# A change to a kernel

A Trainium2 kernel in raw Bass. Each change is traced through the code before it is run; then its result is given, and at the end why.

## The inputs

From the reference program:

~~~python
D_MODEL = 1024
BATCH = 1
SEQ = 256
DEPTH = 2
PLE_DIM = 256
ROPE_THETA = 500000.0
NORM_EPS = 1e-6
Q_BLOCK = 128
DA_HEADS = 4
DA_DQK = 64
DA_DV = 2 * DA_DQK
DA_ROT = DA_DQK // 4
SSD_HEADS = 8
SSD_HEADDIM = 64
SSD_DINNER = SSD_HEADS * SSD_HEADDIM
SSD_GROUPS = 2
SSD_DSTATE = 128
SSD_CONV = 4
SSD_CHUNK = 128
SSD_CONV_DIM = SSD_DINNER + 2 * SSD_GROUPS * SSD_DSTATE
GLA_HEADS = 4
GLA_DK = 64
GLA_DV = 128
GLA_GATE_RANK = 16
GLA_GATE_NORMALIZER = 16.0
GLA_CHUNK = 64
DA_WIDTH = DA_HEADS * DA_DV
GLA_WIDTH = GLA_HEADS * GLA_DV
MIX_WIDTH = DA_WIDTH + SSD_DINNER + GLA_WIDTH
D_FF = -(-8 * D_MODEL // (3 * 256)) * 256
IN_SIZES = (
    DA_HEADS * 2 * DA_DQK,
    DA_HEADS * 2 * DA_DQK,
    DA_WIDTH,
    SSD_DINNER,
    SSD_CONV_DIM,
    SSD_HEADS,
    GLA_HEADS * GLA_DK,
    GLA_HEADS * GLA_DK,
    GLA_WIDTH,
    GLA_WIDTH,
    GLA_GATE_RANK,
)
IN_COLS = sum(IN_SIZES)
IN_SPLITS = tuple(int(v) for v in np.cumsum(IN_SIZES)[:-1])
DEPTH_2 = 1
def setup_inputs(seed=0):
    out = dict(first_inputs(seed))
    for name, value in second_inputs(seed + 1).items():
        if name != "x":
            out[name + "_2"] = value
    return out
def setup_inputs(seed=0):
    import zlib
    import numpy as np
    out = dict(_drawn_inputs(seed))
    spreads = {}
    factors = {'da_q_norm': 3.383,
     'da_k_norm': 4.221,
     'da_lambda_q1': 2.843,
     'da_sub_norm': 3.709,
     'ssd_norm': 2.718,
     'gla_b_gate': 5.251,
     'gla_norm': 3.696,
     'norm1_g_2': 3.499,
     'hg_lower_bounds_2': 3.283,
     'hg_norm_g_2': 5.91,
     'conv_b_2': 3.985,
     'lru_b_r_2': 8.0,
     'lru_b_i_2': 7.051,
     'norm2_g_2': 3.295,
     'b_group_2': 4.441,
     'b_router_2': 5.323,
     'final_g_2': 2.818}
    for name, (base, spread) in spreads.items():
        noise = np.random.default_rng([zlib.crc32(name.encode()), seed]).standard_normal(out[name].shape)
        drawn = base * np.exp(spread * noise) if base else spread * noise
        out[name] = __import__('jax').numpy.asarray(drawn.astype(out[name].dtype))
    for name, factor in factors.items():
        out[name] = (out[name] * factor).astype(out[name].dtype)
    return out
~~~

## The kernel

This version passes the check below. Parts that the changes do not touch are left out, as marked.

~~~python
import math
from contextlib import ExitStack
import concourse.bass as bass
from concourse import mybir
import numpy as np
F32 = mybir.dt.float32
I32 = mybir.dt.int32
U32 = mybir.dt.uint32
ACT = mybir.ActivationFunctionType
ALU = mybir.AluOpType
AX = mybir.AxisListType
P = 128
D = 1024
KD = D // P
SEQ = 256
NT = SEQ // P
# ... lines 17 to 19 left out
NB = 3
# ... lines 21 to 30 left out
NM = 16
NTOK = NM + SEQ
# ... lines 33 to 36 left out
DE = 512
KE = DE // P
SL = 32
TILE_COLS = NT * SL
SLOTS2 = 2 * TILE_COLS
SLOTS4 = 4 * TILE_COLS
PAIRS = NE // 2
NXS = 11
# ... lines 45 to 50 stand in the diff
              + [(PAIRS - 1, 4), (PAIRS - 1, 5)])
LOAD_AT = {load: i for i, load in enumerate(LOAD_ORDER)}
LEVELS = [64, 32, 16, 8, 4, 2, 1]
LAYER_TILES = [
    ("n1", 4), ("q", 2), ("k", 2), ("lr", 1), ("qkT0", 2), ("dt", 1), ("gk", 1), ("xbc0", 2), ("qkT1", 2), ("sc0", 4),
# ... lines 56 to 78 left out
    for layer in range(DEPTH):
# ... lines 80 to 92 left out
TILE, N_TILES = number_tiles()
# ... lines 94 to 96 left out
CP2 = dict(n1=0, lb=8, cw=16, cb=48, br=56, bi=64, lam=72)
# ... lines 98 to 111 left out
    T = lambda name: TILE[name, layer]
# ... lines 113 to 165 left out
def program(nc, d, out):
    LOADS = first_loads(d, 0) + first_loads(d, 1) + second_loads(d)
    n, freed = 0, []
    for _, by in LOADS:
# ... lines 170 to 174 left out
    N_LOADS = len(LOADS)
    assert len(first_loads(d, 0)) == LAYER_CHUNKS
    full_at, filled = [], [0] * NB
    for c, (parts, _) in enumerate(LOADS):
        filled[c % NB] += 16 * len(parts)
        full_at.append(filled[c % NB])
    with ExitStack() as ctx:
# ... lines 182 to 184 left out
        def sem(name):
            if name not in sems:
                sems[name] = ctx.enter_context(nc.semaphore(name))
            return sems[name]
# ... lines 189 to 193 left out
        xn = sb("xn", [P, NT, D])
# ... lines 195 to 201 left out
        ident = sb("ident", [P, P])
# ... lines 203 to 223 left out
        st2 = sb("st2", [P, 64])
# ... lines 225 to 340 left out
        merge_slot = arena[:, (NTOK + CONV - 1 + SEQ) * KD:(NTOK + CONV - 1 + SEQ) * KD + SLOT]
        c = Carve((NTOK + CONV - 1 + SEQ) * KD + SLOT)
        unit_slot, result_slot = c.take(SLOT), c.take(SLOT)
        yE = c.take(D)
        split_part = c.take(2 * DE)
# ... lines 346 to 350 left out
        hidE = bc[:, NBC2:NBC2 + DE]
        silE = mflat[:, 512:1024]
        hidT = mflat[:, 0:512].rearrange("p (k n) -> p k n", k=KE)
        xsE = [v.rearrange("p (k n) -> p k n", k=KD) for v in (mflat[:, 1024:3072], rows_late[:, :])]
        last_hidT = mflat[:, 1024:1536].rearrange("p (k n) -> p k n", k=KE)
        late_pickT = mflat[:, 1536:1536 + P]
        squares = [silE, hidE, mflat[:, 0:512], mflat[:, 1024:1536]]
        gate = bc[:, NBC2 + DE:NBC2 + DE + 64].rearrange("p (t n) -> p t n", t=NT)
        rank = bc[:, NBC2 + DE + 64:NBC2 + DE + 128].rearrange("p (t n) -> p t n", t=NT)
        chosen = s8[:, 22:24, :]
        logits = bc[:, NBC2 + DE + 128:NBC2 + DE + 200].rearrange("p (t e) -> p t e", t=NT)
# ... lines 362 to 372 left out
        expert_slot = [extra_slot[:, :], first_slot, early_slot, ring_slots[0], unit_slot, result_slot, merge_slot,
                       ring_slots[1], ring_slots[2], None, turned_rows[:, 0:SLOT]]
        SPLIT = expert_slot.index(None)
        fin = ring_slots[2][:, 0:D]
        def weight_piece(at, q):
            if at == SPLIT:
                first_q, _, v = [part for part in split_slot if part[0] <= q < part[0] + part[1]][0]
                return v[:, DE * (q - first_q):DE * (q - first_q) + DE]
            return expert_slot[at][:, DE * q:DE * q + DE]
        landings, landed_at = [0] * NXS, []
        for i in range(len(LOAD_ORDER)):
            parts = 1
            if i % NXS == SPLIT:
                parts = len(split_slot)
            elif NXS <= i < NXS + len(REFILL_PARTS):
                parts = REFILL_PARTS[i - NXS]
            elif i >= len(LOAD_ORDER) - 4:
                parts = 0
            landings[i % NXS] += parts
            landed_at.append(landings[i % NXS])
        assert len(expert_slot) == NXS
# ... lines 394 to 399 left out
        def slot(ch, k, n, off=0):
            return ring[:, ch % NB, off:off + k * n].rearrange("p (k n) -> p k n", k=k)
# ... lines 402 to 404 left out
            def next(self, name, by=1):
                self.seen[name] = self.seen.get(name, 0) + by
                return self.seen[name]
        def psum_full(tile):
            return sem(f"psum_full{tile % NPS}")
# ... lines 410 to 413 left out
        def chunk_full(ch):
            return sem(f"chunk_full{ch % NB}")
# ... lines 416 to 418 left out
        def down_blocks(ch, pairs):
            v = slot(ch, 2 * pairs, D).rearrange("p (a l) n -> p a l n", l=2)
            return lambda l, j: v[:, :, l, 512 * j:512 * j + 512]
        def unit_blocks(c, first):
            if c < 3:
                return lambda i, l: slot(first + c, KD, 512)[:, 4 * l:4 * l + 4, 256 * i:256 * i + 256].rearrange("p k (m n) -> p m k n", m=2)
            o = 512 * (c - 3)
            return lambda i, l: slot(first + 4 + l, 4, D)[:, :, o + 256 * i:o + 256 * i + 256].rearrange("p k (m n) -> p m k n", m=2)
# ... lines 427 to 447 left out
        def layer_rows(eng, layer, done, keys=ROW_KEYS):
            for name, key in keys:
                if layer == 0 and name == "lq1":
                    eng.wait_ge(chunk_full(1), full_at[1])
# ... lines 452 to 457 left out
        def _(sp):
# ... lines 459 to 461 left out
            wsrc = [wg, wg, wu, wu, wd, wd]
            def expert_load(at, c6, pair):
                if isinstance(pair, int):
                    v = wsrc[c6][2 * pair + c6 % 2]
                else:
                    v = wsrc[c6][bass.ds(pair * 2 + c6 % 2, 1)].rearrange("e p n -> (e p) n")
                sp.dma_start(expert_slot[at], v).then_inc(sem(f"expert_chunk{at}"), 16)
            def split_load(i, parts):
                n, c6 = LOAD_ORDER[i]
                for q, pieces, v in parts:
                    sp.dma_start(v, wsrc[c6][2 * n + c6 % 2][:, DE * q:DE * q + DE * pieces]).then_inc(sem(f"expert_chunk{SPLIT}"), 16)
            def load(i):
                n, c6 = LOAD_ORDER[i]
                if i % NXS == SPLIT:
                    split_load(i, split_slot)
                else:
                    expert_load(i % NXS, c6, n)
            def refill(first, parts_read):
                parts = REFILL_PARTS[first]
                width = SLOT // parts
                for part in range(parts):
                    if part < parts - 1:
                        parts_read += 1
                        sp.wait_ge(sem("early_parts_read"), parts_read)
                    else:
                        chunk_used(*LOAD_ORDER[first])
                    for at in (first, first + 1):
                        n, c6 = LOAD_ORDER[NXS + at]
# ... lines 490 to 496 stand in the diff
            sp.dma_start(slot(0, 4, 512, 2048), q_weights[:, 4:8, :]).then_inc(chunk_full(0), 16)
            for ch, (parts, _) in enumerate(LOADS):
                if ch == 0:
                    continue
                if ch == N_LOADS - 9:
                    load(0)
                if ch == N_LOADS - 2:
                    sp.wait_ge(sem("lru_ready"), 1)
                    sp.wait_ge(psum_full(TILE["u7", 2] + 3), fills(TILE["u7", 2] + 3))
                    load(1)
                    load(2)
                if ch >= NB:
                    kind, at = freed[ch - NB]
                    if kind == "used":
# ... lines 511 to 516 stand in the diff
                        dst = dst[:, :, part[0][0]:part[0][1]]
                    sp.dma_start(dst, src).then_inc(sem(f"chunk_full{ch % NB}"), 16)
            def chunk_used(n, c6):
                if c6 < 2:
                    sp.wait_ge(sem("gate_full"), n + 1)
                elif c6 < 4:
                    sp.wait_ge(sem("up_full"), n + 1)
                else:
                    sp.wait_ge(sem("y_full"), n * 2 + 2)
            def ring_free(q):
                kind, at = freed[N_LOADS - NB + q]
                if kind == "used":
                    sp.wait_ge(sem("chunks_used"), at)
                else:
                    sp.wait_ge(psum_full(at), fills(at))
            ring_free(0)
            load(3)
            sp.wait_ge(psum_full(TILE["u7", 4] + 3), fills(TILE["u7", 4] + 3))
            load(4)
            sp.wait_ge(sem("merged_ready"), 4)
# ... lines 537 to 542 left out
            sp.wait_ge(sem("m2_ready"), 4)
            split_load(SPLIT, split_slot[2:])
            sp.wait_ge(psum_full(ROUTE_TILE[1]), fills(ROUTE_TILE[1]))
# ... lines 546 to 549 left out
            for i in range(NXS + len(REFILL_PARTS), 6 * PAIRS - 8):
                chunk_used(*LOAD_ORDER[i - NXS])
                load(i)
            def in_parts(n, c6, parts, landed):
                for e in range(2):
                    chunk_used(*LOAD_ORDER[LOAD_AT[n, c6 + e] - NXS])
                width = SLOT // parts
                for part in range(parts):
                    for e in range(2):
                        at = LOAD_AT[n, c6 + e] % NXS
                        sp.dma_start(expert_slot[at][:, width * part:width * part + width],
                                     wsrc[c6 + e][2 * n + e][:, width * part:width * part + width]).then_inc(sem(landed(part, at)), 16)
# ... lines 562 to 568 stand in the diff
            n_passes = sp.value_load(passes[0:1, 0:1], min_val=1, max_val=MAX_PASSES)
            with sp.If(n_passes > 1):
                sp.wait_ge(sem("y_full"), 2 * PAIRS)
                with sp.Fori(1, n_passes) as turn:
                    with sp.Fori(0, PAIRS) as i:
                        n = turn * PAIRS + i
                        for c6 in range(6):
# ... lines 576 to 587 stand in the diff
            g.memset(ident[:, :], 0.0).then_inc(sem("g_zero"), 1)
            g.memset(ones[:, :], 1.0).then_inc(sem("g_zero"), 1)
            g.memset(neg[:, :], 0.0).then_inc(sem("g_zero"), 1)
            g.memset(tri64[:, :], 0.0).then_inc(sem("g_zero"), 1)
            g.memset(gw2[:, :, :], 0.0).then_inc(sem("rows_zero"), 1)
# ... lines 593 to 597 left out
            g.affine_select(out=ident[:, :], in_=ident[:, :], compare_op=ALU.not_equal, fill=1.0, base=0,
                            pattern=[[-1, P]], channel_multiplier=1).then_inc(sem("masks"), 1)
            g.affine_select(out=tri[:, :], in_=ones[:, :], compare_op=ALU.is_ge, fill=0.0, base=0,
                            pattern=[[1, P]], channel_multiplier=-1).then_inc(sem("masks"), 1)
            g.affine_select(out=tri64[:, :], in_=tri64[:, :], compare_op=ALU.is_ge, fill=0.0, base=0,
                            pattern=[[1, P]], channel_multiplier=-1).then_inc(sem("masks"), 1)
            g.affine_select(out=neg[:, :], in_=neg[:, :], compare_op=ALU.is_ge, fill=-1e30, base=0,
                            pattern=[[-1, P]], channel_multiplier=1).then_inc(sem("masks"), 1)
# ... lines 606 to 611 left out
            def rsqrt(cols, at=0):
                g.wait_ge(sem("power_asked"), n.next("power_asked"))
                g.tensor_tensor(st2[:, at:at + cols], st1[:, at:at + cols], mhalf[:, 0:cols], ALU.pow).then_inc(sem("power_done"), 1)
# ... lines 615 to 618 left out
            for layer in range(DEPTH):
# ... lines 620 to 622 left out
                else:
                    g.wait_ge(sem("xn_ready"), NT)
# ... lines 625 to 644 left out
        def _(pe):
            n = Counts()
            mm = nc.tensor.matmul
            def claim(tile):
                if tile >= NPS:
                    pe.wait_ge(psum_free(tile - NPS), fills(tile - NPS))
# ... lines 651 to 658 stand in the diff
                    b = claim(tile + t)
                    for k in range(KD):
                        if ahead is not None and k % 4 == 0:
                            ahead(k // 4)
                        ins = mm(b[:, :], xT[:, k, t0 + P * t:t0 + P * t + P], w[:, k, :], start=(k == 0), stop=(k == KD - 1))
                    ins.then_inc(psum_full(tile + t), 1)
            def channels_out(tile, ch, n0, nt, per, parts=range(4)):
                pe.wait_ge(chunk_full(ch), full_at[ch])
                w = slot(ch, KD, 512)
                for m in parts:
# ... lines 669 to 675 left out
            def transposes(tile, src, cols, q=P):
                b = claim(tile)
                for j, at in enumerate(cols):
                    ins = nc.tensor.transpose(b[:, q * j:q * j + q], src[0:q, at:at + P], ident[0:q, 0:q])
                ins.then_inc(psum_full(tile), 1)
            def turn(tile, src, t, ready):
                pe.wait_ge(sem(ready), n.next(ready))
                for half in range(2):
                    transposes(tile + 2 * t + half, src[:, t, :], [512 * half + P * j for j in range(4)])
# ... lines 685 to 687 left out
            def rows_out(tile, ch, k_chunks, lhs, apart, first_rows=None, lhs_tile=None, ahead={}):
# ... lines 689 to 692 left out
                for k, turns in order:
                    c_ = ch + k // 4
                    if k % 4 == 0 and 0 in turns:
                        pe.wait_ge(chunk_full(c_), full_at[c_])
                    if lhs_tile is not None and 0 in turns and k >= k_chunks - NPS:
                        pe.wait_ge(psum_free(lhs_tile + k), fills(lhs_tile + k))
                    if k in ahead and 0 in turns:
                        ahead[k]()
                    if first_rows is not None and turns == (1,) and k == last:
                        first_rows()
                    w = slot(c_, min(4, k_chunks - (k - k % 4)), D)
                    for t in turns:
# ... lines 705 to 709 left out
                    if k % 4 == 3 and k != last and 1 in turns:
# ... lines 711 to 722 left out
            pe.wait_ge(sem("masks"), 4)
            b = claim(TILE["cp"])
            nc.tensor.transpose(b[:, 0:KD], prow1[0:KD, :], ident[0:KD, 0:KD]).then_inc(psum_full(TILE["cp"]), 1)
            def first_ahead(half):
                half_turned(TILE["n1", 0], 0, half)
                if half:
# ... lines 729 to 741 stand in the diff
                        tile = TILE["cp_rest"] + i
                        b = claim(tile)
                        nc.tensor.transpose(b[:, 0:r], src[0:r, :], ident[0:r, 0:r]).then_inc(psum_full(tile), 1)
                tokens_out(T("q"), ch, [1], ahead=lambda half: half_turned(T("n1"), 1, half))
                tokens_out(T("k"), ch + 1, [1])
                pe.wait_ge(chunk_full(ch + 2), full_at[ch + 2])
                b = claim(T("lr"))
                w = slot(ch + 2, KD, 24)
                for k in range(KD):
                    q = 32 * (k % 4)
                    ins = mm(b[q:q + 24, 0:SEQ], w[:, k, :], xT[:, k, NM:NTOK], start=(k < 4), stop=(k >= 4), skip_group_check=True)
# ... lines 753 to 772 left out
                channels_out(T("xbc0"), ch + 3, NM, SEQ, 2, range(2))
# ... lines 774 to 788 left out
                channels_out(T("xbc0"), ch + 3, NM, SEQ, 2, range(2, 4))
                qk_turn(1)
                scores(0)
                channels_out(T("xbc1"), ch + 4, NM, SEQ, 2)
                scores(1)
                channels_out(T("gqk"), ch + 5, NM, SEQ, 2)
                pe.wait_ge(sem("conv_ready"), n.next("conv_ready"))
                for i in range(3):
                    tile = T("xbT") + i
                    b = claim(tile)
                    for j in range(4 if i < 2 else 2):
                        src = cx[:, j, P * i:P * i + P] if i < 2 else cx[:, 4 + j, 0:P]
                        ins = nc.tensor.transpose(b[:, P * j:P * j + P], src, ident[:, :])
                    ins.then_inc(psum_full(tile), 1)
                tokens_out(T("gv"), ch + 6, [0])
                pe.wait_ge(sem("gla_ready"), n.next("gla_ready"))
                b = claim(T("keT"))
                for t in range(NT):
                    for j in range(2):
                        o = P * (2 * t + j)
                        ins = nc.tensor.transpose(b[:, o:o + P], ke[:, j, P * t:P * t + P], ident[:, :])
                ins.then_inc(psum_full(T("keT")), 1)
                tokens_out(T("gv"), ch + 6, [1])
# ... lines 812 to 870 left out
                tokens_out(T("v"), ch + 7)
# ... lines 872 to 930 left out
                pe.wait_ge(chunk_full(ch), full_at[ch])
                out(0, "p2", "p1")
                mix_turned("ssdT")
                pe.wait_ge(chunk_full(ch + 1), full_at[ch + 1])
# ... lines 935 to 944 left out
                pe.wait_ge(chunk_full(ch + 2), full_at[ch + 2])
# ... lines 946 to 988 left out
                pe.wait_ge(chunk_full(ch), full_at[ch])
# ... lines 990 to 994 left out
                pe.wait_ge(chunk_full(ch + 1), full_at[ch + 1])
# ... lines 996 to 1000 left out
                for c_ in range(1, FFN_CHUNKS):
                    if c_ >= 2:
                        pe.wait_ge(chunk_full(ch + c_), full_at[ch + c_])
# ... lines 1004 to 1023 left out
                for j in range(DOWN_CHUNKS - 2):
                    pe.wait_ge(chunk_full(ch + j), full_at[ch + j])
# ... lines 1026 to 1033 left out
                for j in range(DOWN_CHUNKS - 2, DOWN_CHUNKS):
                    pe.wait_ge(chunk_full(ch + j), full_at[ch + j])
# ... lines 1036 to 1055 left out
                for c in range(2):
                    pe.wait_ge(chunk_full(ch + c), full_at[ch + c])
# ... lines 1058 to 1079 left out
            pe.wait_ge(chunk_full(ch), full_at[ch])
# ... lines 1081 to 1088 left out
            def lx_out(i):
                c_ = ch + 2 + i // 2
                pe.wait_ge(chunk_full(c_), full_at[c_])
# ... lines 1092 to 1098 left out
            def rows_of(name, i, c_):
                pe.wait_ge(chunk_full(c_), full_at[c_])
# ... lines 1101 to 1159 left out
            def unit_out(u):
                uc = unit_chunk[u]
                pe.wait_ge(chunk_full(uc), full_at[uc])
# ... lines 1163 to 1186 left out
            pe.wait_ge(chunk_full(r), full_at[r])
# ... lines 1188 to 1215 left out
            for c in range(3):
                pe.wait_ge(chunk_full(UNIT_AT + c), full_at[UNIT_AT + c])
# ... lines 1218 to 1220 left out
            pe.wait_ge(chunk_full(ch), full_at[ch])
# ... lines 1222 to 1230 left out
            for part in range(2):
                pe.wait_ge(chunk_full(ch + part), full_at[ch + part])
# ... lines 1233 to 1264 left out
            for k in range(KD):
                if k % 4 == 0:
                    pe.wait_ge(chunk_full(ch + k // 4), full_at[ch + k // 4])
# ... lines 1268 to 1315 left out
            def gather(picks, before):
# ... lines 1317 to 1319 left out
                for q in range(2):
                    for c4 in range(4):
                        for t in range(NT):
                            ins = mm(places(moe_bank[2 + q], SLOTS2 * c4, 2, t), xn[:, t, 512 * q + P * c4:512 * q + P * c4 + P],
                                     pick[:, t, 0:2 * SL], start=True, stop=True)
                    ins.then_inc(sem("xs_full"), 1)
            def gather_two(two, part, first_bank, before):
# ... lines 1327 to 1330 left out
                for q in range(2):
                    for c2 in range(2):
                        o = P * (4 * part + 2 * q + c2)
                        for t in range(NT):
                            ins = mm(places(moe_bank[first_bank + q], SLOTS4 * c2, 4, t), xn[:, t, o:o + P], pick[:, t, :], start=True, stop=True)
                    ins.then_inc(sem("xs_full"), 1)
            def landed(n, c6):
                if isinstance(n, int):
                    at = LOAD_AT[n, c6] % NXS
                    if n < PAIRS - 2 or c6 < 4:
                        pe.wait_ge(sem(f"expert_chunk{at}"), 16 * landed_at[LOAD_AT[n, c6]])
# ... lines 1342 to 1349 left out
            def expand(n, chunk, bank, half_ready, all_ready):
                late = isinstance(n, int) and n == PAIRS - 1
                if late:
                    pe.wait_ge(sem("late_up" if chunk else "late_gate"), 32)
                    w = [lambda q, at=LOAD_AT[n, chunk + e] % NXS: weight_piece(at, q) for e in range(2)]
# ... lines 1355 to 1357 left out
                for k in range(KD):
# ... lines 1359 to 1368 left out
                    if isinstance(n, int) and LOAD_AT[n, chunk] < len(REFILL_PARTS) and k < KD - 1 and (k + 1) % (KD // REFILL_PARTS[LOAD_AT[n, chunk]]) == 0:
# ... lines 1370 to 1378 left out
            def residual(i):
                t, half = i // 2, i % 2
                mm(moe_bank[4 + i][:, :], ident[:, :], xn[:, t, :].rearrange("p (k j) -> p j k", k=KD)[:, 64 * half:64 * half + 64, :],
# ... lines 1382 to 1388 left out
            def hidden_turned(n):
                pe.wait_ge(sem("hid_ready"), n + 1)
                for m in range(KE):
                    ins = nc.tensor.transpose(moe_bank[0][:, P * m:P * m + P], hidE[:, P * m:P * m + P], ident[:, :])
                ins.then_inc(sem("hidT_full"), 1)
            def picks_turned(n):
                pe.wait_ge(sem("pickw_ready"), n + 1)
                nc.tensor.transpose(moe_bank[1][:, 0:P], pickw_rows, ident[:, :]).then_inc(sem("pickT_full"), 1)
            def down(n, w, half, k, rows=hidT):
                for e in range(2):
                    for t in range(NT):
                        at, src = 2 * SL * t + SL * e, TILE_COLS * e + SL * t
                        ins = mm(moe_bank[2 + half][at:at + SL, :], rows[:, k, src:src + SL], w[e](2 * k + half),
                                 start=(k == 0), stop=(k == KE - 1), skip_group_check=True)
# ... lines 1403 to 1405 left out
            def rows_down(n):
                w = down_weights(n)
                for half in range(2):
                    for k in range(KE):
# ... lines 1410 to 1451 left out
            for k in range(KE):
                pe.wait_ge(sem(f"late_down{k}"), 32)
                for half in range(2):
                    ins = down(PAIRS - 2, w_late, half, k)
                    if k == KE - 1:
                        ins.then_inc(sem("y_full"), 1)
                if k == 1:
                    hidden_turned(PAIRS - 1)
                    picks_turned(PAIRS - 2)
            picks_turned(PAIRS - 1)
# ... lines 1462 to 1469 stand in the diff
            def pair(n):
                gather(n + 1 + FIRST_GATHERS - PAIRS, n)
                pe.wait_ge(sem("hidT_ready"), n)
                pe.wait_ge(sem("pickT_ready"), n)
                expand(n, 0, 0, n * 2 + 1, n * 2 + 2).then_inc(sem("gate_full"), 1)
# ... lines 1475 to 1480 left out
            with pe.If(n_passes > 1):
                with pe.Fori(1, n_passes) as turn:
                    with pe.Fori(0, PAIRS) as i:
                        pair(turn * PAIRS + i)
# ... lines 1485 to 1490 left out
        def _(act):
# ... lines 1492 to 1503 left out
            for name, key, cnt in (("n1", "norm1_g_2", 8), ("cb", "conv_b_2", 8), ("br", "lru_b_r_2", 8),
# ... lines 1505 to 1537 left out
            for layer in range(DEPTH):
# ... lines 1539 to 1564 left out
                for q in range(4):
                    ins = act.activation(lrT[32 * q:32 * q + 24, :], psum[T("lr") % NPS][32 * q:32 * q + 24, 0:SEQ], ACT.Copy)
# ... lines 1567 to 1623 left out
                for f in range(2):
                    tile = T("ffn") + f
                    act.wait_ge(psum_full(tile), fills(tile))
                    act.activation(sil[:, f, :], psum[tile % NPS][:, 0:SEQ], ACT.Silu).then_inc(sem("silu_done"), 1)
# ... lines 1628 to 1745 left out
            with act.If(n_passes > 1):
                with act.Fori(1, n_passes) as turn:
                    with act.Fori(0, PAIRS) as i:
                        pair(turn * PAIRS + i, False)
# ... lines 1750 to 1753 left out
                    act.wait_ge(sem("rows_gained"), i)
                act.activation(squares[i], moe_bank[4 + 2 * t + half][:, :], ACT.Square, scale=D ** -0.5,
                               accum_out=st1[:, 40 + i:41 + i]).then_inc(sem("squares_done"), 1)
            act.wait_ge(sem("first_scale_ready"), 1)
# ... lines 1758 to 1763 stand in the diff
            TT, TS, STT = nc.vector.tensor_tensor, nc.vector.tensor_scalar, nc.vector.scalar_tensor_tensor
            def bank(tile):
                return psum[tile % NPS]
            def rsqrt(cols, width):
                TS(st1[:, 0:cols], st1[:, 0:cols], 1.0 / width, EPS, ALU.mult, ALU.add).then_inc(sem("power_asked"), 1)
                v.wait_ge(sem("power_done"), n.next("power_done"))
            def sum_squares(t):
                nc.vector.tensor_tensor_reduce(out=xn[:, t, :], in0=h[:, t, :], in1=h[:, t, :], scale=1.0, scalar=0.0,
# ... lines 1772 to 1777 stand in the diff
            def half_evac(tile, t, half, gain):
                k = tile + 2 * t + half
                v.wait_ge(psum_full(k), fills(k))
                TT(xT[:, 4 * half:4 * half + 4, NM + P * t:NM + P * t + P], bank(k)[:, :].rearrange("p (j t) -> p j t", j=4),
# ... lines 1782 to 1846 left out
            def squares(t, half, begin):
# ... lines 1848 to 1850 left out
                nc.vector.tensor_tensor_reduce(out=xn[:, t, o:o + 512], in0=h[:, t, o:o + 512], in1=h[:, t, o:o + 512], scale=1.0, scalar=0.0,
# ... lines 1852 to 1858 left out
            def layer_end(layer, tile, gain):
# ... lines 1860 to 1875 left out
                scaled(0)
# ... lines 1877 to 1889 left out
                scaled(1)
                norm_evac(tile, 1, gain)
            for layer in range(DEPTH):
                T = lambda name: TILE[name, layer]
                cpl = cp1[:, ROWS1 * layer:ROWS1 * layer + ROWS1]
# ... lines 1895 to 1908 stand in the diff
                    v.wait_ge(sem("bc1_loaded"), 16 * N_ROWS)
                if layer == 0:
                    v.wait_ge(sem("bc_loaded"), 16 * (N_ROWS + 1))
                    v.wait_ge(sem("consts"), 1)
                    nc.vector.tensor_copy(posf[:, :], pos[:, :]).then_inc(sem("dve_step"), 1)
# ... lines 1914 to 1927 left out
                def qk_squares(t):
                    v.wait_ge(psum_free(T("q") + t), fills(T("q") + t))
                    v.wait_ge(psum_free(T("k") + t), fills(T("k") + t))
                    TT(xn[:, t, :], tm[:, t, 0:1024], tm[:, t, 0:1024], ALU.mult).then_inc(sem("dve_step"), 1)
                    v.wait_ge(sem("dve_step"), n.next("dve_step"))
                    nc.vector.reduce_sum(st1[:, 16 * t:16 * t + 16], xn[:, t, :].rearrange("p (h d) -> p h d", d=DQK), axis=AX.X).then_inc(sem("dve_step"), 1)
                    v.wait_ge(sem("dve_step"), n.next("dve_step"))
                    TS(st1[:, 16 * t:16 * t + 16], st1[:, 16 * t:16 * t + 16], 1.0 / DQK, EPS, ALU.mult, ALU.add).then_inc(sem("power_asked"), 1)
                def qk_turned(t):
                    v.wait_ge(sem("power_done"), n.next("power_done"))
                    TT(qk[t], qk[t], st2[:, 16 * t:16 * t + 16].unsqueeze(2).to_broadcast([P, 16, DQK]), ALU.mult).then_inc(sem("dve_step"), 1)
                    v.wait_ge(sem("dve_step"), n.next("dve_step"))
                    for i, name in enumerate(("gq", "gk")):
# ... lines 1941 to 1946 left out
                    r = [xn[:, t, 128 * i:128 * i + 128].rearrange("p (h d) -> p h d", d=8) for i in range(4)]
# ... lines 1948 to 1964 left out
                def conv(m0):
                    k = T("xbc0") + m0 // 2 if m0 < 4 else T("xbc1") + (m0 - 4) // 2
                    v.wait_ge(psum_free(k), fills(k))
                    for m in range(m0, m0 + 2):
                        TS(cx[:, m, :], xbc[:, m, 0:SEQ], cpl[:, 16 + m:17 + m], cpl[:, 48 + m:49 + m], ALU.mult, ALU.add).then_inc(sem("dve_step"), 1)
                        v.wait_ge(sem("dve_step"), n.next("dve_step"))
                        for j in range(1, CONV):
                            STT(cx[:, m, :], xbc[:, m, j:j + SEQ], cpl[:, 16 + 8 * j + m:17 + 8 * j + m], cx[:, m, :], ALU.mult, ALU.add).then_inc(sem("dve_step"), 1)
# ... lines 1973 to 2014 left out
                def head_norm(dst_t, heads, width, gain, factor):
                    per = heads // NT
                    for t in range(NT):
                        dd = dst_t(t)
                        sq = xn[:, t, 0:per * width]
# ... lines 2020 to 2024 left out
                    for t in range(NT):
                        dd = dst_t(t).rearrange("p (h d) -> p h d", d=width)
                        TT(dd, dd, st2[:, per * t:per * t + per].unsqueeze(2).to_broadcast([P, per, width]), ALU.mult).then_inc(sem("dve_step"), 1)
# ... lines 2028 to 2031 left out
                if layer == 0:
# ... lines 2033 to 2036 left out
                    v.wait_ge(sem("masks"), 4)
                    nc.vector.tensor_reduce(dt_rows[:, :], ident[:, :].rearrange("p (q r) -> p r q", q=4)[:, GLA_RANK:GLA_RANK + 8, :],
# ... lines 2039 to 2231 left out
                def out_chunk_sums(j):
# ... lines 2233 to 2236 left out
                    v.wait_ge(chunk_full(ch), full_at[ch])
# ... lines 2238 to 2247 left out
                def gate_up_sums(c):
# ... lines 2249 to 2251 left out
                    v.wait_ge(chunk_full(ch), full_at[ch])
# ... lines 2253 to 2272 left out
                def down_sums(j):
# ... lines 2274 to 2278 left out
                    v.wait_ge(chunk_full(ch), full_at[ch])
# ... lines 2280 to 2330 left out
                for c in range(FFN_CHUNKS):
                    if c:
                        gate_up_out(c)
                    if c == 4:
                        if layer == DEPTH - 1:
# ... lines 2336 to 2340 left out
                            v.wait_ge(sem("power_done"), n.next("power_done"))
                            TS(hmeta[0:NM, :], hmeta[0:NM, :], st2[0:NM, 2:3], None, ALU.mult).then_inc(sem("meta_ready"), 1)
                            TT(s8[:, 16, 0:4], cp2[:, 8:12], cp2[:, 12:16], ALU.subtract).then_inc(sem("act_input_ready"), 1)
                            v.wait_ge(sem("act_input_ready"), n.next("act_input_ready"))
                        if layer == 0:
# ... lines 2346 to 2350 left out
                            v.wait_ge(sem("masks"), 4)
# ... lines 2352 to 2358 left out
                            nc.vector.tensor_copy(lev[:, 7, :], ident[:, :]).then_inc(sem("dve_step"), 1)
# ... lines 2360 to 2373 left out
                    else:
                        for f in range(2):
                            k = T("ffn") + f
                            v.wait_ge(sem("silu_done"), n.next("silu_done"))
                            TT(hid[:, f, :], sil[:, f, :], bank(k)[:, SEQ:2 * SEQ], ALU.mult).then_inc(psum_free(k), 1)
# ... lines 2379 to 2399 left out
                for c in range(2):
                    ch = layer * LAYER_CHUNKS + GATE_AT + c
                    v.wait_ge(chunk_full(ch), full_at[ch])
# ... lines 2403 to 2513 left out
            for t in range(NT):
                o3 = oa[:, t, :].rearrange("p (h d) -> p h d", d=P)
                TT(o3, o3, st2[:, 4 * t:4 * t + 4].unsqueeze(2).to_broadcast([P, 4, P]), ALU.mult).then_inc(sem("dve_step"), 1)
# ... lines 2517 to 2541 left out
            def unit_w_sums(c):
                w, ws = unit_blocks(c, UNIT_AT), unit_wsum[c]
                for ch in ((UNIT_AT + c,) if c < 3 else (UNIT_AT + 4, UNIT_AT + 5)):
                    v.wait_ge(chunk_full(ch), full_at[ch])
# ... lines 2546 to 2650 left out
            def rows_merged(t):
# ... lines 2652 to 2658 left out
                if t:
                    parts = ((0, 0), (1, 0), (0, 1), (1, 1))
                else:
                    parts = ((0, 0), (0, 1), (1, 0), (1, 1))
# ... lines 2663 to 2673 left out
            def choice(t):
                k = ROUTE_TILE[t]
                v.wait_ge(sem("power_done"), n.next("power_done"))
# ... lines 2677 to 2783 left out
            def hidden(n):
                v.wait_ge(sem("sil_ready"), n + 1)
                v.wait_ge(sem("up_full"), n + 1)
                TT(hidE.rearrange("p (m j) -> p j m", m=KE), silE.rearrange("p (j m) -> p j m", m=KE),
                   moe_bank[1][:, :].rearrange("p (j m) -> p j m", m=KE), ALU.mult).then_inc(sem("hid_ready"), 1)
            def hidden_back(n, dst=hidT):
                v.wait_ge(sem("hidT_full"), n + 1)
                nc.vector.tensor_copy(dst, moe_bank[0][:, :].rearrange("p (k n) -> p k n", k=KE)).then_inc(sem("hidT_ready"), 1)
# ... lines 2792 to 2831 left out
            with v.If(n_passes > 1):
                with v.Fori(1, n_passes) as turn:
                    TS(rank, rank, float(SL), None, ALU.subtract).then_inc(sem("rank_shifted"), 1)
                    with v.Fori(0, PAIRS) as i:
                        n_ = turn * PAIRS + i
                        v.wait_ge(sem("rank_shifted"), turn + 1)
# ... lines 2838 to 2844 left out
            def gained(t, half):
                o = 512 * half
                TT(xn[:, t, o:o + 512], moe_bank[4 + 2 * t + half][:, :], fin[:, o:o + 512], ALU.mult).then_inc(sem("rows_gained"), 1)
# ... lines 2848 to 2862 left out
            v.wait_ge(sem("power_done"), n.next("power_done"))
            v.sem_inc(sem("first_scale_ready"), 1)
            v.wait_ge(sem("power_done"), n.next("power_done"))
            for half in range(2):
                row = xn[:, 1, 512 * half:512 * half + 512]
                TS(row, row, st2[:, 1:2], None, ALU.mult).then_inc(sem("rows_scaled1"), 1)
# ... lines 2869 to 2890 left out
~~~

## The check

Each version is built for the chip and then run in the instruction-level simulator with its race detector on. The run must end, and the outputs must be finite and agree with the reference within bounds. A version can fail by a data race, a semaphore race, a deadlock, NaN or inf, wrong values, a read of memory that it has not written, or a refusal by the build. The simulator fills memory that was never written with NaN and refuses most reads of bytes that still belong to an earlier tile. The race detector takes semaphore waits and drains, with what follows from them, as order. Queue order serves between TensorE's matmuls and transposes, except in the row-tile case below; on another engine it does not order a compute instruction's write after an earlier compute instruction's read, whatever the distance. It also counts as data races, when nothing orders them, two engines on one PSUM bank and 32-partition quadrant, reads included; two matmuls from different row tiles of one tiling mode into one bank and quadrant; and two Pool instructions in which different Q7 cores both read or both write the same 16 partitions, the cores being counted from each operand's start partition. A wait on an engine's compute instruction covers its earlier compute instructions. Most reads of SBUF or PSUM bytes last written under another tensor's name are refused, padding included.

## Change 1, to the kernel above

~~~diff
--- before.py
+++ after.py
@@ -45,6 +45,7 @@
 ARENA = 22724
 MAX_PASSES = P // SL
 REFILL_PARTS = (4, 4, 2, 2, 2, 2, 2, 2)
+LAST_PARTS = ((0, 2), (2, 2), (4, 2), (6, 1), (7, 1))
 RESIDUAL_AT = 9
 FIRST_GATHERS = 2 + PAIRS // 2 - 1
 LOAD_ORDER = ([(0, c6) for c6 in range(4)] + [load for n in range(1, PAIRS) for load in [(n, c6) for c6 in range(4)] + [(n - 1, 4), (n - 1, 5)]]
@@ -490,7 +491,7 @@
                         sp.dma_start(expert_slot[at][:, width * part:width * part + width],
                                      wsrc[c6][2 * n + c6 % 2][:, width * part:width * part + width]).then_inc(sem(f"expert_chunk{at}"), 16)
                 return parts_read
-            q_weights = LOADS[0][0][0][3]
+            q_weights, k_weights = LOADS[0][0][0][3], LOADS[1][0][0][3]
             sp.dma_start(h[:, 0, :], d["x"][0, 0:P, :]).then_inc(sem("x_loaded0"), 16)
             sp.dma_start(slot(0, 4, 512), q_weights[:, 0:4, :]).then_inc(sem("first_part_full"), 16)
             sp.dma_start(h[:, 1, :], d["x"][0, P:SEQ, :]).then_inc(sem("x_loaded1"), 16)
@@ -511,6 +512,9 @@
                         sp.wait_ge(sem("chunks_used"), at)
                     else:
                         sp.wait_ge(psum_full(at), fills(at))
+                if ch == 1:
+                    sp.dma_start(slot(1, 4, 512), k_weights[:, 0:4, :]).then_inc(sem("first_part_full"), 16)
+                    parts = [(2048, 4, 512, k_weights[:, 4:8, :])]
                 for off, k, nn, src, *part in parts:
                     dst = slot(ch, k, nn, off)
                     if part:
@@ -562,7 +566,13 @@
             in_parts(PAIRS - 1, 0, 2, lambda part, at: f"expert_chunk{at}" if part else "late_gate")
             in_parts(PAIRS - 1, 2, 2, lambda part, at: f"expert_chunk{at}" if part else "late_up")
             in_parts(PAIRS - 2, 4, KE, lambda part, at: f"late_down{part}")
-            in_parts(PAIRS - 1, 4, KE, lambda part, at: f"last_down{part}")
+            for e in range(2):
+                chunk_used(*LOAD_ORDER[LOAD_AT[PAIRS - 1, 4 + e] - NXS])
+            for part, (q, pieces) in enumerate(LAST_PARTS):
+                for e in range(2):
+                    at = LOAD_AT[PAIRS - 1, 4 + e] % NXS
+                    sp.dma_start(expert_slot[at][:, DE * q:DE * q + DE * pieces],
+                                 wsrc[4 + e][2 * PAIRS - 2 + e][:, DE * q:DE * q + DE * pieces]).then_inc(sem(f"last_down{part}"), 16)
             chunk_used(*LOAD_ORDER[len(LOAD_ORDER) - NXS])
             sp.dma_start(fin, d["final_g_2"].partition_broadcast(P)).then_inc(sem("late_rows_loaded"), 16)
             sp.wait_ge(sem("passes_ready"), 1)
@@ -576,12 +586,11 @@
                             if c6 % 2 == 0:
                                 chunk_used(n - 1, c6)
                             expert_load(c6, c6, i)
-            for t in range(NT):
-                for half in range(2):
-                    o = 512 * half
-                    sp.wait_ge(sem(f"rows_scaled{t}"), half + 1)
-                    sp.dma_start(out[0, P * t:P * t + P, o:o + 512], xn[:, t, o:o + 512]).then_inc(sem("out_stored"), 16)
-            sp.wait_ge(sem("out_stored"), 16 * 2 * NT)
+            for half in range(2):
+                o = 512 * half
+                sp.wait_ge(sem("rows_scaled0"), half + 1)
+                sp.dma_start(out[0, 0:P, o:o + 512], xn[:, 0, o:o + 512]).then_inc(sem("out_stored"), 16)
+            sp.wait_ge(sem("out_stored"), 16 * 3)
         @block.gpsimd
         def _(g):
             n = Counts()
@@ -651,8 +660,8 @@
                 return psum[tile % NPS]
             def half_turned(tile, t, half):
                 pe.wait_ge(psum_free(tile + 2 * t + half), fills(tile + 2 * t + half))
-            def tokens_out(tile, ch, turns=range(NT), t0=NM, ahead=None):
-                if ch:
+            def tokens_out(tile, ch, turns=range(NT), t0=NM, ahead=None, whole=True):
+                if whole:
                     pe.wait_ge(chunk_full(ch), full_at[ch])
                 w = slot(ch, KD, 512)
                 for t in turns:
@@ -729,13 +738,31 @@
                     pe.wait_ge(chunk_full(0), full_at[0])
                 else:
                     pe.wait_ge(sem("first_part_full"), 16)
+            def turn_scaled(t):
+                pe.wait_ge(sem("xn_ready"), n.next("xn_ready"))
+                for half in range(2):
+                    tile = TILE["n1", 0] + 2 * t + half
+                    b = claim(tile)
+                    for j in range(4):
+                        o = 512 * half + P * j
+                        ins = mm(b[:, P * j:P * j + P], h[:, t, o:o + P], xn[:, t, 0:P], start=True, stop=True)
+                    ins.then_inc(psum_full(tile), 1)
+            def second_ahead(half):
+                if half:
+                    pe.wait_ge(chunk_full(1), full_at[1])
+                    turn_scaled(1)
+                else:
+                    pe.wait_ge(sem("first_part_full"), 32)
             ch = 0
             for layer in range(DEPTH):
                 T = lambda name: TILE[name, layer]
                 if layer == 0:
-                    turn(T("n1"), xn, 0, "xn_ready")
-                tokens_out(T("q"), ch, [0], ahead=first_ahead if layer == 0 else lambda half: half_turned(T("n1"), 0, half))
-                tokens_out(T("k"), ch + 1, [0], ahead=lambda half: turn(T("n1"), xn, 1, "xn_ready") if half else None)
+                    turn_scaled(0)
+                    tokens_out(T("q"), ch, [0], ahead=first_ahead, whole=False)
+                    tokens_out(T("k"), ch + 1, [0], ahead=second_ahead, whole=False)
+                else:
+                    tokens_out(T("q"), ch, [0], ahead=lambda half: half_turned(T("n1"), 0, half))
+                    tokens_out(T("k"), ch + 1, [0], ahead=lambda half: turn(T("n1"), xn, 1, "xn_ready") if half else None)
                 if layer == 0:
                     pe.wait_ge(sem("rows_loaded"), 16 * 16)
                     for i, (src, r) in enumerate(((prow1, DEPTH * ROWS1), (prow2, 80))):
@@ -1462,8 +1489,9 @@
             sum_up(PAIRS - 2, False, late_pickT)
             pe.wait_ge(sem("hidT_ready"), PAIRS)
             for k in range(KE):
-                pe.wait_ge(sem(f"last_down{k}"), 32)
                 for half in range(2):
+                    if half == 0 or k == KE - 1:
+                        pe.wait_ge(sem(f"last_down{k + half}"), 32)
                     ins = down(PAIRS - 1, w_last, half, k, last_hidT)
                     if k == KE - 1:
                         ins.then_inc(sem("y_full"), 1)
@@ -1758,6 +1786,8 @@
             for half in range(2):
                 row = xn[:, 0, 512 * half:512 * half + 512]
                 act.activation(row, row, ACT.Copy, scale=st2[:, 0:1]).then_inc(sem("rows_scaled0"), 1)
+            act.wait_ge(sem("rows_scaled1"), 2)
+            act.dma_start(out[0, P:SEQ, :], xn[:, 1, :]).then_inc(sem("out_stored"), 16)
         @block.vector
         def _(v):
             n = Counts()
@@ -1772,6 +1802,10 @@
                                                op0=ALU.mult, op1=ALU.add, accum_out=st1[:, t:t + 1]).then_inc(sem("dve_step"), 1)
                 v.wait_ge(sem("dve_step"), n.next("dve_step"))
                 TS(st1[:, t:t + 1], st1[:, t:t + 1], 1.0 / D, EPS, ALU.mult, ALU.add).then_inc(sem("power_asked"), 1)
+            def scale_first(t):
+                v.wait_ge(sem("masks"), 1)
+                v.wait_ge(sem("power_done"), n.next("power_done"))
+                TS(xn[:, t, 0:P], ident[:, :], st2[:, t:t + 1], None, ALU.mult).then_inc(sem("xn_ready"), 1)
             def scaled(t):
                 v.wait_ge(sem("power_done"), n.next("power_done"))
                 TS(xn[:, t, :], h[:, t, :], st2[:, t:t + 1], None, ALU.mult).then_inc(sem("xn_ready"), 1)
@@ -1895,14 +1929,14 @@
                 if layer == 0:
                     v.wait_ge(sem("x_loaded0"), 16)
                     sum_squares(0)
-                    scaled(0)
+                    scale_first(0)
                     v.wait_ge(psum_full(TILE["cp"]), fills(TILE["cp"]))
                     nc.vector.tensor_copy(cp1[:, 0:KD], bank(TILE["cp"])[:, 0:KD]).then_inc(psum_free(TILE["cp"]), 1)
                     v.wait_ge(psum_free(TILE["cp"]), fills(TILE["cp"]))
                     norm_evac(T("n1"), 0, cpl[:, 0:8])
                     v.wait_ge(sem("x_loaded1"), 16)
                     sum_squares(1)
-                    scaled(1)
+                    scale_first(1)
                     norm_evac(T("n1"), 1, cpl[:, 0:8])
                 else:
                     layer_end(layer - 1, T("n1"), cpl[:, 0:8])
~~~

### Trace

1. The hunks, in order.
 - `LAST_PARTS`: five (first piece, pieces) pairs over pieces 0 to 7.
 - SP prologue: `k_weights` is taken from `LOADS[1]`.
 - SP at `ch == 1`: chunk 1 is split. k-rows 0:4 go to `slot(1, 4, 512)` with `first_part_full`; rows 4:8 go to offset 2048 with `chunk_full(1)`.
 - SP last-down loads: five parts of widths 1024, 1024, 1024, 512, 512, on `last_down0` to `last_down4`.
 - SP stores: only t = 0 stays, and the final wait becomes 48.
 - PE `tokens_out`: `if ch` becomes `if whole`.
 - PE `turn_scaled` and `second_ahead`: layer 0 turns x by a matmul against a scaled identity.
 - PE last down loop: wait on `last_down{k + half}`.
 - ACT: stores row tile 1.
 - DVE `scale_first`: writes `xn[:, t, 0:P]` as ident times the row scale.

2. `turn_scaled` arithmetic. The matmul gives `lhsT.T @ rhs` with lhsT = `h[:, t, o:o+P]` (tokens by channels) and rhs = diag(s). The result is channels by tokens, each column scaled by its token's factor, which is the transpose of the old `xn` block. For half 0, o runs 0, 128, 256, 384 and fills bank columns 0:512; half 1 starts at 512. Each matmul starts and stops with disjoint columns, so clearing the bank's written bits loses no sum. Operands are fp32 SBUF [128,128] and the output fits one 2 KiB bank.

3. Who writes the operands? DVE waits on `x_loaded0` (or `x_loaded1`) before `sum_squares(t)`, then `scale_first` waits on `masks` ≥ 1 and `power_done`, writes, and increments `xn_ready`. PE's `n.next("xn_ready")` gives 1 then 2. Thus h, ident and the scale are reached through DVE's chain. Can `masks` ≥ 1 come from another mask? The ident select is the first of the four Pool selects, and a wait on an engine's compute instruction covers its earlier compute instructions, so value 1 means ident is done. `sum_squares(1)` writes `xn[:, 1, :]`, apart from tile 0's diagonal. `qk_squares(t)` later overwrites `xn[:, t, :]` only after `psum_free` of the q and k tiles, which depend on PE products after the turn.

4. PE order for layer 0. `turn_scaled(0)` fills tiles n1+0 and n1+1. `tokens_out(q, 0, [0])` claims its bank, then at k = 0 calls `first_ahead(0)`: `half_turned`, then `pe.wait_ge(sem("first_part_full"), 16)`. At k = 4 it waits for `chunk_full(0)`. Then k's call: at k = 0 `second_ahead(0)` waits for `first_part_full` ≥ 32; at k = 4 it waits for `chunk_full(1)` and turns tile 1 into other banks. With `whole=False` these calls skip the entry wait, and the ahead callbacks supply it. The later q call for turn 1 now waits on `chunk_full(0)`, already met.

5. Increments on `first_part_full`. SP issues: x half 0; `slot(0, 4, 512)` from `q_weights[:, 0:4, :]` with `first_part_full` +16; x half 1; the second q half with `chunk_full(0)`; then the loop. At ch = 0 it continues. At ch = 1, `ch == N_LOADS - 9` and `ch == N_LOADS - 2` do not apply to this early chunk, and `ch >= NB` is 1 >= 3, false, so no wait stands before the new `sp.dma_start(slot(1, 4, 512), ...).then_inc(sem("first_part_full"), 16)`. The two increments of 16 are therefore in flight together on one semaphore.

6. Can the wait for 16 be met without the q half landed? The Trainium skill's DMA page says that a DMA's +16 comes as separate increments from engines that finish independently, and that with two DMAs in flight sharing a semaphore the count for the earlier can be filled by the later's completions; SP queue order is not completion order. For instance, 15 from q and 1 from k make 16 while one engine's q rows are missing. Is there any later gate before the first q matmul reads `w[:, 0, :]`? `half_turned` waits on DVE's evacuation, which rests on x and the norms, not on q weights. `chunk_full(0)` comes only at k = 4 and counts the second half. Nothing makes the k DMA wait for PE's wait to pass. The wait at 16 can be met by different increments: a semaphore race. The previous code had one DMA on this semaphore, so 16 was its whole total there.

7. Does the wait for 32 repair it? It requires all increments, so k's reads are covered, but it comes after the q matmuls of k = 0 to 7 have been queued. It leaves the earlier wait as it is.

8. Chunk 1 totals. The q idiom takes `parts[0][3]` as an 8-block source, and `tokens_out` reads chunk 1 as `slot(ch, KD, 512)`. The replacement has one part and adds 16 to `chunk_full(1)`. `full_at[1]` is 16 if `LOADS[1]` has one part; the definition is left out, so the count is not decided here. Offset 2048 is 4 × 512, the right start of the second half.

9. Last-down parts. `down` reads piece `2 * k + half`. For k = 0, half 0 waits for `last_down0`, pieces 0 and 1; k = 1 waits for part 1, pieces 2 and 3; k = 2 for part 2, pieces 4 and 5; k = 3, half 0 for part 3, piece 6; half 1 for `last_down4`, piece 7. Each semaphore gets exactly 32 from its two experts, so every wait needs its whole total. Both `chunk_used` waits still precede the writes, and `wsrc[4 + e][2 * PAIRS - 2 + e]` is the old index with n = PAIRS - 1.

10. Stores. SP issues two stores of row tile 0, waiting on `rows_scaled0` 1 and 2; ACT issues one of row tile 1 after `rows_scaled1` ≥ 2, when both DVE halves are written. The total is 48 and SP waits for 48, so all three must land. The removed tile 1 waits on SP have their counterpart on ACT, and the destinations are disjoint.

11. Weighing. The turned matmul, the diagonal, the last-down parts and the stores hold on the printed lines. The shared `first_part_full` does not: its wait at 16 stands while a second, unordered DMA adds to the same semaphore, at the very start of the program and by construction rather than on a rare schedule. The same gap leaves the q-weight read unordered with its load, but the semaphore itself is the first thing a detector should object to. The forecast is a semaphore race on `first_part_full`.

Verdict before the run: it fails with a semaphore race (chance of passing: 6 in 100).

### Result

The version failed with a semaphore race.

~~~text
SemaphoreRace: PE (I-663) waits for semaphore $101 first_part_full >= 16, which can be met by SP (I-53) (incremented it to 16) and also by SP (I-56) (incremented it to 32): on hardware the wait may pass after either.
~~~

## Trying a fix

Steps 5 and 6 found this fault: PE's wait I-663 is `first_ahead`'s wait for 16, SP's I-53 is the q half and I-56 the k half, counting to 32. The k half needs a semaphore of its own, with 16 as its whole total.

~~~diff
--- before.py
+++ after.py
@@ -514,5 +514,5 @@
                         sp.wait_ge(psum_full(at), fills(at))
                 if ch == 1:
-                    sp.dma_start(slot(1, 4, 512), k_weights[:, 0:4, :]).then_inc(sem("first_part_full"), 16)
+                    sp.dma_start(slot(1, 4, 512), k_weights[:, 0:4, :]).then_inc(sem("second_part_full"), 16)
                     parts = [(2048, 4, 512, k_weights[:, 4:8, :])]
                 for off, k, nn, src, *part in parts:
@@ -753,5 +753,5 @@
                     turn_scaled(1)
                 else:
-                    pe.wait_ge(sem("first_part_full"), 32)
+                    pe.wait_ge(sem("second_part_full"), 16)
             ch = 0
             for layer in range(DEPTH):
~~~

Each half now has one DMA and one wait for its whole total, so neither wait can be met by the other load. The patch takes one more semaphore, and `full_at[1]` still rests on `LOADS[1]` likely having one part. The turned matmuls, last-down parts and stores could hide a second fault behind this early stop, but their printed orderings hold, so a pass is likely. Chance of passing: 88 in 100.

The patched version passed the check.

The run confirms that separate semaphores close the race and that `full_at[1]`, which the forecast rested on a left-out line, agrees with the split chunk; the patched version was not run on a chip. The patch cures the fault and adds no wait. It gives up no overlap and no part of the change, only one more semaphore. The last-down parts and the stores ran only together with the rest.

## Why change 1 failed

The rule is in the message: a wait that either of two DMAs can meet does not show which of them has landed. The k half's increments are ordered neither after PE's wait for 16 nor after the q half's increments, which that wait is meant to count. The Trainium skill's DMA page gives the mechanism, separate engine completions that make up each 16.

A chip would likely be harmed (not run): the early q matmuls could read weights that have not landed. The skill reports stale reads of this kind on trn2.

The trace in hindsight. The forecast was right, by the cause that the message names. Step 5 decided it, with step 6, which found no other gate before k = 4. Step 7 also holds: the wait for 32 comes too late for q. Step 8 left `full_at[1]` open because `LOADS[1]` is left out; the patched version keeps that split, so its pass under this check settles the doubt there. The unordered q-weight read named in step 11 has the same cause, and the patched version does not have it.

To carry over. When an increment is added to a semaphore that is already waited on, check for every wait that each increment it does not count is ordered after that wait or after the increments that it counts; one that is ordered after neither can meet the wait in their place.
